# A change to a kernel

A Trainium2 kernel in raw Bass. Each change is traced through the code before it is run; then its result is given, and at the end why.

## The inputs

From the reference program:

~~~python
D_MODEL = 1024
BATCH = 1
SEQ = 128
DEPTH = 4
DEC_BATCH = 1
DEC_SEQ = 128
PAST_LEN = 128
GRID_W = 64
N_MIXERS = 3
N_POOL_LAYERS = (DEPTH + 2) // 3
N_ATTN_LAYERS = (DEPTH + 1) // 3
N_FOURIER_LAYERS = DEPTH // 3
POOL_WINDOWS = (2, 4, 8, 16)
POOL_GROUPS = 4
POOL_CH = D_MODEL // POOL_GROUPS
HEAD_DIM = 64
N_HEADS = D_MODEL // HEAD_DIM
WIN_ROWS = 8
WIN_COLS = 16
FOURIER_GROUPS = 4
N_EXPERTS = 16
N_EXPERT_GROUPS = 4
EXPERTS_PER_GROUP = N_EXPERTS // N_EXPERT_GROUPS
TOP_K = 2
D_EXPERT = 512
EPS = 1e-6
ATTN_SCALE = HEAD_DIM ** -0.5
kernel_name = 'hybrid_pool_natten_fourier_moe_dit_step'
_drawn_inputs = setup_inputs
def setup_inputs(seed: int = 0) -> dict:
    key = jax.random.key(seed)
    kk = jax.random.split(key, 24)
    D = D_MODEL
    def nrm(k, shape, s):
        return jax.random.normal(k, shape, jnp.float32) * s
    return {
        'x_prompt': nrm(kk[0], (BATCH, SEQ, D), 1.0),
        'x_sample': nrm(kk[1], (DEC_BATCH, DEC_SEQ, D), 1.0),
        'cache_k': nrm(kk[2], (DEC_BATCH, N_ATTN_LAYERS, PAST_LEN, N_HEADS, HEAD_DIM), 1.0),
        'cache_v': nrm(kk[3], (DEC_BATCH, N_ATTN_LAYERS, PAST_LEN, N_HEADS, HEAD_DIM), 1.0),
        'c': nrm(kk[4], (DEC_BATCH, D), 1.0),
        'c_ctx': nrm(kk[5], (D,), 1.0),
        'ada_w': nrm(kk[6], (DEPTH, D, 6 * D), 0.5 * D ** -0.5),
        'ada_b': nrm(kk[7], (DEPTH, 6 * D), 0.01),
        'norm1_g': 1.0 + nrm(kk[8], (DEPTH, D), 0.1),
        'norm2_g': 1.0 + nrm(kk[9], (DEPTH, D), 0.1),
        'pool_w': nrm(kk[10], (N_POOL_LAYERS, POOL_GROUPS, POOL_CH, POOL_CH), POOL_CH ** -0.5),
        'pool_scale': 1.0 + nrm(kk[11], (N_POOL_LAYERS, D), 0.1),
        'attn_wqkv': nrm(kk[12], (N_ATTN_LAYERS, D, 3 * D), D ** -0.5),
        'attn_wo': nrm(kk[13], (N_ATTN_LAYERS, D, D), D ** -0.5),
        'attn_rpb': nrm(kk[14], (N_ATTN_LAYERS, N_HEADS, 2 * WIN_ROWS - 1, 2 * WIN_COLS - 1), 0.1),
        'fourier_w': nrm(kk[15], (N_FOURIER_LAYERS, D, D), D ** -0.5),
        'router_w': nrm(kk[16], (D, N_EXPERTS), D ** -0.5),
        'router_b': nrm(kk[17], (N_EXPERTS,), 0.01),
        'moe_w_gate': nrm(kk[18], (DEPTH, N_EXPERTS, D, D_EXPERT), D ** -0.5),
        'moe_w_up': nrm(kk[19], (DEPTH, N_EXPERTS, D, D_EXPERT), D ** -0.5),
        'moe_w_down': nrm(kk[20], (DEPTH, N_EXPERTS, D_EXPERT, D), D_EXPERT ** -0.5),
        'final_norm_g': 1.0 + nrm(kk[21], (D,), 0.1),
    }
def setup_inputs(seed=0):
    import zlib
    import numpy as np
    out = dict(_drawn_inputs(seed))
    spreads = {}
    factors = {}
    for name, (base, spread) in spreads.items():
        noise = np.random.default_rng([zlib.crc32(name.encode()), seed]).standard_normal(out[name].shape)
        drawn = base * np.exp(spread * noise) if base else spread * noise
        out[name] = __import__('jax').numpy.asarray(drawn.astype(out[name].dtype))
    for name, factor in factors.items():
        out[name] = (out[name] * factor).astype(out[name].dtype)
    return out
~~~

## The kernel

This version passes the check below. Parts that the changes do not touch are left out, as marked.

~~~python
from contextlib import ExitStack
import numpy as np
import concourse.bass as bass
from concourse import mybir
F32 = mybir.dt.float32
F32R = mybir.dt.float32r
I32 = mybir.dt.int32
ALU = mybir.AluOpType
ACT = mybir.ActivationFunctionType
AX_X = mybir.AxisListType.X
P = 128
D = 1024
DB = D // P
SEQ = 128
NSEQ = 2
T = NSEQ * SEQ
DEPTH = 4
# ... lines 18 to 20 left out
E = 16
GROUP = 4
NG = E // GROUP
# ... lines 24 to 32 left out
KINDS = [l % 3 for l in range(DEPTH)]
HALF = D // 2
RING = 12
UNIT = 2048
THIRDS = 3
# ... lines 38 to 49 left out
]
FILLS = {1: (3, [4, 5, 8, 8]), 2: (9, [0, 1, 5, 5]), 3: (11, [0, 1, 3, 4])}
GROUP_UNITS = [
    (kind, e, h)
    for block, e in (("gu", 0), ("gu", 1), ("dn", 0), ("gu", 2), ("gu", 3), ("dn", 1), ("dn", 2), ("dn", 3))
    for kind, h in ([("gate", 0), ("up", 0), ("gate", 1), ("up", 1)] if block == "gu" else [("dn", 0), ("dn", 1)])
]
# ... lines 57 to 66 stand in the diff
    return 16 * sum(1 for of in SIDES[:l + 1] if side in of.values())
UNIT_AT, EXPERTS_AT, FIRST_OF_LAYER = {}, [], []
_n = 0
for _l in range(DEPTH):
    FIRST_OF_LAYER.append(_n)
    for _u in BEFORE_EXPERTS[_l]:
        UNIT_AT[_u] = _n
        _n += 1
    EXPERTS_AT.append(_n)
    _n += LAYER_UNITS
# ... lines 77 to 91 stand in the diff
DOWN_BANKS = [B_G, B_Y]
ACTS = 3
GATES_W = 2 * GROUP
TURNED_W = SEQ + GATES_W
HT_BANKS = [[0, 1, 2, B_ACC + 2], [B_ACC, B_ACC + 1, B_ACC + 2, B_ACC + 3]]
POOL_BANKS = [B_ACC + 3, B_ACC + 2, B_ACC, B_ACC + 1]
B_PART, B_LOG, TOKEN_BANKS = 0, B_Y, [B_ACC, B_ACC + 1, B_ACC + 2, B_T]
GATE_BANKS = [[(0, 1, 2, 2), (0, 1, 1, 1)], [(0, 1, 6, 7), (0, 1, 2, 7)], [(0, 1, 2, 3), (0, 1, 2, 7)], [(0, 1, 2, 2), (0, 1, 1, 1)]]
SQUARES = [2, 8, 3, 4, 3, 4, 3, 8, 3]
SQUARES_BY = [sum(SQUARES[:n + 1]) for n in range(2 * DEPTH + 1)]
PIECES = [1, 4, 2, 2, 2, 2, 2, 4, 2]
TURNED_BEFORE = [n - (n > 4) for n in range(2 * DEPTH)]
GROWN_BY = {3 * l + c: 2 * l + c for l in range(DEPTH) for c in (1, 2)}
C_IDENT, C_TRI, C_ONES, C_IOTA, C_SEL = 0, 128, 256, 384, 512
C_LIMITS, C_BEFORE, C_THRESH, C_PARTS, C_END = 1024, 1027, 1043, 1083, 1099
VALS = NSEQ * NG + NSEQ
def host_constants():
    i = np.arange(P)
    base = np.zeros((P, C_END), np.float32)
# ... lines 111 to 121 left out
    j = np.arange(GROUP)
    base[:, C_BEFORE:C_BEFORE + 16] = (j[None, :] < j[:, None]).reshape(1, 16)
    base[:, C_THRESH:C_THRESH + 4 * VALS] = np.concatenate([np.tile(j - 1, NSEQ * NG), np.tile(j - 2, NSEQ)])[None, :]
    base[:, C_PARTS:C_PARTS + E] = i[:, None] % 32 == np.arange(E)[None, :]
    pool = np.zeros((P, 4, P), np.float32)
    for g, win in enumerate((2, 4, 8, 16)):
# ... lines 128 to 138 left out
    half = SEQ // 2
    wn = 2 * np.pi * np.outer(i, i) / SEQ
    four[:, 0:half + 1] = np.cos(wn[:, 0:half + 1]) / np.sqrt(SEQ)
    four[:, half + 1:SEQ] = -np.sin(wn[:, 1:half]) / np.sqrt(SEQ)
# ... lines 143 to 147 left out
def landed(at, l, base):
    return base * 32 + (16 * (at // RING + 1) - 128 * l)
def used(u, l, base):
    return base * NU + (u + 1 - LAYER_UNITS * l)
def build(nc, x_prompt, x_sample, cache_k, cache_v, c, c_ctx, ada_w, ada_b, norm1_g, norm2_g, pool_w,
# ... lines 153 to 156 left out
    with ctx:
        def sb(name, shape, dt=F32, stack=ctx):
            return stack.enter_context(nc.sbuf_tensor(name, shape, dt))
        def sem(name):
            return ctx.enter_context(nc.semaphore(name))
        x = sb("x", [P, NSEQ, D])
        ring = sb("ring", [P, RING, UNIT])
        const = sb("const", [P, C_END])
        mods = sb("mods", [P, DEPTH, 6 * DB, NSEQ])
        amul = sb("amul", [P, DEPTH, 2, DB, NSEQ])
# ... lines 167 to 174 left out
        g2x = sb("g2x", [P, NSEQ, HALF])
        grow = sb("grow", [P, 2, 512])
        rows = sb("rows", [P, 512])
# ... lines 178 to 184 left out
        posx = sb("posx", [P, MAX_ROUNDS * NG + 1, NSEQ, GROUP])
        gx = sb("gx", [P, NG, NSEQ, GROUP])
        rounds = sb("rounds", [P, DEPTH], I32)
        r_sc = sb("r_sc", [P, NSEQ, E])
        r_val = sb("r_val", [P, VALS, GROUP])
        r_ge = sb("r_ge", [P, VALS, 16])
        r_by = sb("r_by", [P, 2, VALS, GROUP])
        r_pair = r_by[:, :, :, :].rearrange("p i n e -> p (i n e)")[:, 0:NSEQ * NG * 6].rearrange("p (n i) -> p n i", i=6)
        mstat = r_ge[:, 0:2, 0:12].rearrange("p a (i n) -> p a i n", i=3)
        r_top = sb("r_top", [P, VALS, GROUP])
# ... lines 195 to 197 left out
        r_pm = sb("r_pm", [P, NSEQ, NG, GROUP])
        r_cnt = sb("r_cnt", [P, 8])
        gslot = sb("gslot", [P, GROUP])
        spare = sb("spare", [P, UNIT])
        gpair = sb("gpair", [P, GROUP, 2])
        idg = sb("idg", [P, NSEQ, TURNED_W], F32R)
        ident = const[:, C_IDENT:C_IDENT + P]
# ... lines 205 to 208 left out
        before = const[:, C_BEFORE:C_BEFORE + 16]
        thresh = const[:, C_THRESH:C_THRESH + 4 * VALS].rearrange("p (n e) -> p n e", e=GROUP)
        parts = const[:, C_PARTS:C_PARTS + E]
        cond = vecs[:, 0:16]
        with ExitStack() as moe:
            hT = sb("hT", [P, DB, T], F32, moe)
            xh = sb("xh", [P, NSEQ, D], F32, moe)
            h_hi = sb("h_hi", [P, NSEQ, D], F32R, moe)
            h_lo = sb("h_lo", [P, NSEQ, D], F32R, moe)
            xg = sb("xg", [P, DB, GROUP, SLOTS], F32, moe)
            onehot = sb("onehot", [P, NSEQ, GROUP, P], F32R, moe)
            onehotT = sb("onehotT", [P, GROUP * NSEQ, TURNED_W], F32R, moe)
# ... lines 221 to 223 left out
        with ExitStack() as moe2:
            sb("moe2_hT", [P, DB, T], F32, moe2)
            y_hi = sb("y_hi", [P, NSEQ, HALF], F32R, moe2)
            y_lo = sb("y_lo", [P, NSEQ, HALF], F32R, moe2)
# ... lines 228 to 255 left out
            sb("last_experts", [P, 13 * D + 64], F32, last)
            gain = sb("gain", [P, D], F32, last)
        with ExitStack() as sd:
            sb("sd_before", [P, 11 * D], F32, sd)
            turned_side = sb("turned_side", [P, UNIT], F32, sd)
        with ExitStack() as bh:
            sb("bh_experts", [P, 13 * D + 64], F32, bh)
# ... lines 263 to 269 stand in the diff
            fsum = sb("fsum", [P, DB, T], F32, fr)
            fsine = sb("fsine", [P, 4, 2 * NSEQ, SEQ // 2], F32, fr)
            sb("fr_more", [P, D], F32, fr)
            fT = sb("fT", [P, DB, T], F32, fr)
            sb("fr_experts", [P, 3 * D + 64], F32, fr)
            kfour = sb("kfour", [P, P + 1024], F32, fr)
        psr = {0: psr_first, DEPTH - 1: grow[:, (DEPTH - 1) % 2, :]}
        part_sums = xh[:, 0, 0:T]
        oT = [o_first[:, b, :] if b < 4 else hT[:, b, :] for b in range(DB)]
        knew = ck
        ps = ctx.enter_context(nc.psum_tensor("ps", [P, 8, 512], F32))
        bias_dram = nc.dram_tensor("bias_rows", [3, P, HEADS], F32, kind="Internal").ap()
        s_vec_in = sem("s_vec_in")
        s_x_in = sem("s_x_in")
        s_rw_in = sem("s_rw_in")
        s_zero = sem("s_zero")
        s_vt = sem("s_vt")
        s_vecs = sem("s_vecs")
        s_cact = sem("s_cact")
        s_slot = [sem(f"s_slot{k}") for k in range(RING)]
        s_side = {side: sem(f"s_side_{side}") for side in sides}
# ... lines 291 to 296 stand in the diff
        s_begun = sem("s_begun")
        s_adat = sem("s_adat")
        s_mod = sem("s_mod")
        s_grow = sem("s_grow")
        s_bc1 = sem("s_bc1")
        s_gb = sem("s_gb")
        s_bc2 = sem("s_bc2")
# ... lines 304 to 350 left out
        s_lg = sem("s_lg")
        s_sig = sem("s_sig")
        s_tok = sem("s_tok")
# ... lines 354 to 363 left out
        s_yf = sem("s_yf")
        s_yh = sem("s_yh")
# ... lines 366 to 386 left out
        SUM_BANKS = [0, 1, 2, B_ACC + 2]
        SPECTRUM_BANKS = [4, 5, 7, 6]
        COS, SIN = SEQ // 2 + 1, SEQ // 2 - 1
        SINES_AT = 2 * NSEQ * COS
# ... lines 391 to 394 left out
        def _(sp):
            def load(at, src):
                sp.dma_start(ring[:, at % RING, :], src).then_inc(s_slot[at % RING], 16)
            def load_wide(at, src):
                sp.dma_start(ring[:, at % RING, :].rearrange("p (b n) -> p b n", n=512), src).then_inc(s_slot[at % RING], 16)
            def room(at, l, base):
                if at >= RING:
                    sp.wait_ge(s_used, used(USE_OF[at - RING], l, base))
            def before_experts(l, base):
                for n, (kind, a, b) in enumerate(BEFORE_EXPERTS[l]):
                    at = place(FIRST_OF_LAYER[l] + n, l)
                    room(at, l, base)
                    if kind == "ada":
                        t = a % THIRDS
                        load(at, ada_w[a // THIRDS, b * P:(b + 1) * P, t * UNIT:(t + 1) * UNIT])
                    elif kind == "pool":
                        sp.dma_start(ring[:, at % RING, :].rearrange("p (g b d) -> p g b d", g=4, b=2),
                                     pool_w[a].rearrange("g (b p) d -> p g b d", p=P)).then_inc(s_slot[at % RING], 16)
                    else:
                        w = {"qkv": attn_wqkv, "wo": attn_wo, "four": fourier_w}[kind][0]
                        load_wide(at, w.rearrange("(b p) n -> p b n", p=P)[:, 4 * b:4 * b + 4, a * 512:(a + 1) * 512])
# ... lines 416 to 443 stand in the diff
                for v, (kind, e, h) in enumerate(GROUP_UNITS):
# ... lines 445 to 457 stand in the diff
                    with sp.Fori(NG, n * NG) as k:
                        group(l, base, k)
                base = sp.snap(base + n * NG)
            for s in range(NSEQ):
                for r in range(2):
                    sp.wait_ge(s_yo, 2 * s + r + 1)
                    cols = slice(r * HALF, (r + 1) * HALF)
                    sp.dma_start((y_prompt, y_sample)[s][0][:, cols], x[:, s, cols]).then_inc(s_out, 16)
            sp.wait_ge(s_out, 64)
        @block.gpsimd
        def _(pool):
# ... lines 469 to 521 left out
            pool.wait_ge(s_behind, DEPTH - 1)
            pool.dma_start(gain[:, :], final_norm_g.partition_broadcast(P)).then_inc(s_kc, 16)
        @block.scalar
        def _(ac):
# ... lines 526 to 539 left out
            def normed_rows(n, src):
                ac.wait_ge(s_ms, n + 1)
                nc.scalar.activation(rt[:, :], ms[:, :], ACT.Sqrt).then_inc(s_rt, 1)
                if n == 2 * DEPTH:
                    return
                ac.wait_ge(s_rs, n + 1)
                for r in range(2):
                    nc.scalar.activation(xh[:, 0, r * HALF:(r + 1) * HALF], src[r], ACT.Copy, scale=rs[:, 0:1]).then_inc(s_xha, 1)
            X_ROWS = [x[:, 0, r * HALF:(r + 1) * HALF] for r in range(2)]
            SUMS = [ps[:, B_ACC + r, :] for r in range(2)]
            def squares_of_sums(l, base):
                ac.wait_ge(s_cmb, base * 4)
                for r in range(2):
                    square(SUMS[r], 0, r, r * HALF, HALF)
                ac.wait_ge(s_xd, 2 * l - 1)
                square(x[:, 1, 0:HALF], 1, 0, 0, HALF)
# ... lines 556 to 558 left out
            def modulated(l, which, n):
                ac.wait_ge(s_mod, 3 * l + (1 if which == 0 else 3))
                for j in (0, 2):
                    ac.wait_ge(s_hp, 4 * TURNED_BEFORE[n] + j + 1)
                    for b in (2 * j, 2 * j + 1):
                        for s in range(NSEQ):
                            at = (b % 2) * T + s * SEQ
                            ins = nc.scalar.activation(hT[:, b, s * SEQ:(s + 1) * SEQ], ps[:, HT_BANKS[n % 2][j], at:at + SEQ],
# ... lines 567 to 569 left out
            def first_gate_rows(l, s):
                for j in range(2):
                    ac.wait_ge(s_bc1, 4 * l + 2 * s + j + 1)
                    nc.scalar.activation(gb[:, s, j * HALF:(j + 1) * HALF], ps[:, GATE_BANKS[l][s][j], :],
# ... lines 574 to 596 left out
            def projected(l):
                for i in range(4):
                    ac.wait_ge(s_xr, XR_BEFORE[l] + i + 1)
                    cc, s = i // 2, i % 2
                    square(x[:, s, cc * HALF:(cc + 1) * HALF], s, cc, cc * HALF, HALF)
            def attention(l, base):
# ... lines 603 to 608 left out
                def blocks(of, b, n):
                    return of[:, b:b + n, :].rearrange("p d t -> p (d t)")
                def exps(hp):
# ... lines 612 to 614 left out
                    for e in range(2):
                        for half, (a, b) in enumerate(((0, P), (P, 3 * P))):
                            nc.scalar.activation(soft[:, hp % 2, e, a:b], ps[:, 6 + e, a:b], ACT.Exp, scale=SCALE,
                                                 bias=mstat[:, hp % 2, 1, 2 * e + half:2 * e + half + 1],
                                                 accum_out=mstat[:, hp % 2, 2, 2 * e + half:2 * e + half + 1]
# ... lines 620 to 664 left out
            def fourier(l):
                for i in range(4):
# ... lines 667 to 670 left out
                    first = bank[:, 0:SINES_AT].rearrange("p (c n) -> p c n", n=COS)
                    for c in range(2 * NSEQ):
                        g, s = 2 * (i // 2) + c // NSEQ, c % NSEQ
                        ends = fT[:, 2 * g + i % 2, s * SEQ:(s + 1) * SEQ].rearrange("p (e n) -> p e n", e=2)[:, :, 0]
                        ins = nc.scalar.activation(ends, first[:, c, 0:COS:COS - 1], ACT.Copy)
# ... lines 676 to 678 left out
            def router(l):
# ... lines 680 to 682 left out
                def high(i):
                    ac.wait_ge(s_tok, 4 * l + i + 1)
# ... lines 685 to 688 left out
                ac.wait_ge(s_lg, l + 1)
# ... lines 690 to 694 left out
            def group(l, it, first):
                it4 = ac.snap(it * 4)
                it8 = ac.snap(it * 8)
                it3 = ac.snap(it * 3)
                for j in range(4):
                    ac.wait_ge(s_ga, it4 + (j + 1))
                    nc.scalar.activation(xg[:, 2 * j:2 * j + 2, :, :].rearrange("p b e s -> p (b e s)"),
                                         ps[:, (B_G, B_T)[j % 2], :], ACT.Copy).then_inc(s_xg, 1)
                def copy_gate_up(e):
                    ac.wait_ge(s_used, used(EXPERTS_AT[l] + AT_IN_GROUP[("up", e, 1)], l, it))
                    nc.scalar.activation(gu[:, :, :], ps[:, B_GU, :].rearrange("p (m j) -> p j m", j=FB),
                                         ACT.Copy).then_inc(s_guc, 1)
                def silu(e):
                    ac.wait_ge(s_turn, it4 + (e + 1))
                    nc.scalar.activation(sg[:, :, :], ps[:, B_T, :].rearrange("p (j c) -> p j c", c=P)[:, :, 0:SLOTS],
                                         ACT.Silu).then_inc(s_silu, 1)
                def high_y(e):
                    if e > 0 or not first:
                        ac.wait_ge(s_cmb, it4 + e)
                    for s in range(NSEQ):
                        ac.wait_ge(s_yf, it8 + (2 * e + s + 1))
                        nc.scalar.activation(y_hi[:, s, :], y[:, s, :], ACT.Copy).then_inc(s_yh, 1)
                copy_gate_up(0)
                for i in range(3):
                    n = min(3, GROUP * NSEQ - 3 * i)
                    ac.wait_ge(s_oht, it3 + (i + 1))
                    nc.scalar.activation(onehotT[:, 3 * i:3 * i + n, :].rearrange("p e t -> p (e t)"),
                                         ps[:, TURNED_BANKS[i], 0:n * TURNED_W], ACT.Copy).then_inc(s_ohs, 1)
                silu(0)
                copy_gate_up(1)
                high_y(0)
                silu(1)
                copy_gate_up(2)
                silu(2)
                copy_gate_up(3)
                silu(3)
                for e in range(1, GROUP):
                    high_y(e)
            base = 0
            for l in range(DEPTH):
# ... lines 735 to 760 left out
                group(l, ac.snap(base + 0), True)
                ac.wait_ge(s_rounds, l + 1)
                n = ac.value_load(rounds[0:1, l:l + 1], min_val=1, max_val=MAX_ROUNDS)
                with ac.Fori(1, n * NG) as k:
                    group(l, ac.snap(base + k), False)
                base = ac.snap(base + n * NG)
                nc.scalar.preload_act_table(ACT.Sqrt)
            squares_of_sums(DEPTH, base)
            normed_rows(2 * DEPTH, None)
        @block.vector
        def _(v):
# ... lines 772 to 778 left out
            v.memset(posx[:, MAX_ROUNDS * NG, :, :], -1.0).then_inc(s_posx, 1)
            for s in range(NSEQ):
                v.tensor_copy(idg[:, s, 0:SEQ], ident).then_inc(s_idg, 1)
            v.memset(grow[:, :, :], 0.0).then_inc(s_y, 2 * GROUP)
# ... lines 783 to 796 left out
            X_ROWS = [x[:, 1, r * HALF:(r + 1) * HALF] for r in range(2)]
            SUMS = [ps[:, B_ACC + 2 + r, :] for r in range(2)]
            def normed_rows():
                for r in range(2):
                    v.tensor_scalar(xh[:, 1, r * HALF:(r + 1) * HALF], X_ROWS[r], rs[:, 1:2], None, ALU.mult).then_inc(s_xhd, 1)
            def new_rows(l, base):
# ... lines 803 to 806 left out
                link(v.scalar_tensor_tensor(xh[:, 1, HALF:D], X_ROWS[1], 1.0, X_ROWS[1], ALU.mult, ALU.mult,
                                            accum_out=ssq[:, 1, 1:2]))
            def modulated(l, which, n):
                v.wait_ge(s_mod, 3 * l + (1 if which == 0 else 3))
                for j in (1, 3):
                    v.wait_ge(s_hp, 4 * TURNED_BEFORE[n] + j + 1)
                    for b in (2 * j, 2 * j + 1):
                        for s in range(NSEQ):
                            at = (b % 2) * T + s * SEQ
                            ins = v.tensor_scalar(hT[:, b, s * SEQ:(s + 1) * SEQ], ps[:, HT_BANKS[n % 2][j], at:at + SEQ],
# ... lines 817 to 819 left out
            def ada_rows(t, l, base):
                v.wait_ge(s_used, used(UNIT_AT[("ada", t, ADA_UNITS - 1)], l, base))
                v.wait_ge(s_adab[t % 2], 64 * (t // 2 + 1))
                v.tensor_tensor(rows[:, :], ps[:, B_ADA, :], adabr[:, t % 2, :], ALU.add).then_inc(s_rows, 1)
                of, cc = t // THIRDS, t % THIRDS
                if cc > 0:
                    v.wait_ge(s_rows, t + 1)
                half = slice(0, 64) if cc == 1 else slice(64, 128)
                if cc == 1 and KINDS[of] == 0:
                    v.wait_ge(s_psr, 32 * (of // 3 + 1))
                    v.tensor_tensor(grow[half, of % 2, :], rows[half, :], psr[of][half, :], ALU.mult).then_inc(s_grow, 1)
                elif cc > 0:
                    v.tensor_copy(grow[half, of % 2, :], rows[half, :]).then_inc(s_grow, 1)
# ... lines 833 to 837 left out
            def ada_mods(t):
                of, cc = t // THIRDS, t % THIRDS
                v.wait_ge(s_adat, t + 1)
                ins = v.tensor_copy(mods[:, of, cc * 16:(cc + 1) * 16, :].rearrange("p (j m) s -> p j m s", j=4),
# ... lines 842 to 844 left out
                else:
                    link(ins)
                    which = cc // 2
                    gain = vecs[:, 16 + which * 32 + of * DB:16 + which * 32 + (of + 1) * DB]
                    v.scalar_tensor_tensor(amul[:, of, which, :, :], mods[:, of, (1 + 3 * which) * DB:(2 + 3 * which) * DB, :], 1.0,
# ... lines 850 to 867 left out
            def projected(l, name, done_before, banks):
                for cc in range(2):
                    cols = slice(cc * HALF, (cc + 1) * HALF)
# ... lines 871 to 876 left out
            def attention(l):
# ... lines 878 to 884 left out
                def blocks(of, b, n):
                    return of[:, b:b + n, :].rearrange("p d t -> p (d t)")
# ... lines 887 to 894 left out
                def normalise(hp):
# ... lines 896 to 898 left out
                    for half, (a, b) in enumerate(((0, P), (P, 3 * P))):
                        r = mstat[:, par, 0, half:4:2].unsqueeze(2).to_broadcast([P, 2, b - a])
# ... lines 901 to 953 left out
            def token_sums(l):
                v.wait_ge(s_mod, 3 * l + 1)
                for j in range(1, 4, 2):
# ... lines 957 to 965 left out
                    first = fsum[:, 2 * j - 2:2 * j + 2, :].rearrange("p b (s n) -> p b s n", s=NSEQ)[:, :, :, 0]
                    v.scalar_tensor_tensor(first, mods[:, l, 2 * j - 2:2 * j + 2, :], SEQ ** 0.5, first, ALU.mult, ALU.add).then_inc(s_f1s, 1)
            def fourier(l):
                def spectrum(i):
                    v.wait_ge(s_f2a, 2 * i + 2)
                    blocks = fT[:, 4 * (i // 2) + i % 2:4 * (i // 2) + i % 2 + 3, :]
                    of = ps[:, SPECTRUM_BANKS[i], 0:SINES_AT].rearrange("p (c n) -> p c n", n=COS)
                    for c in range(2):
                        up = blocks[:, 2 * c, :].rearrange("p (s n) -> p s n", s=NSEQ)
                        cosine, sine = of[:, 2 * c:2 * c + 2, 1:SIN + 1], fsine[:, i, 2 * c:2 * c + 2, 0:SIN]
# ... lines 976 to 993 left out
            def router(l):
# ... lines 995 to 999 left out
                sel = r_val[:, 0:NSEQ * NG, :]
# ... lines 1001 to 1003 left out
                for i in range(3):
                    m = 3 - i
                    ins = v.tensor_tensor(r_pair[:, :, at:at + m], sel[:, :, i:i + 1].to_broadcast([P, NSEQ * NG, m]),
# ... lines 1007 to 1009 left out
                link(v.tensor_reduce(r_val[:, NSEQ * NG:VALS, :].rearrange("p s g -> p (s g)"), r_pair[:, :, :], AX_X, ALU.max))
# ... lines 1011 to 1020 left out
                best = r_top[:, NSEQ * NG:VALS, :].rearrange("p s g -> p (s g)")
                v.tensor_tensor(mask.rearrange("p s (g e) -> p (s g) e", e=GROUP), r_top[:, 0:NSEQ * NG, :],
                                best.unsqueeze(2).to_broadcast([P, NSEQ * NG, GROUP]), ALU.mult).then_inc(s_mask, 1)
# ... lines 1024 to 1031 left out
                def places(r):
                    return v.tensor_scalar(posx[:, r * NG:(r + 1) * NG, :, :], pm.rearrange("p s g e -> p g s e"),
                                           -1.0 - SLOTS * r, None, ALU.add)
                link(places(0))
            def after_first_places(l):
# ... lines 1037 to 1040 left out
                for s in range(NSEQ):
                    ins = v.tensor_scalar(gx[:, :, s, :], r_w[:, s, :].rearrange("p (g e) -> p g e", g=NG),
                                          r_den[:, s:s + 1], None, ALU.mult)
                link(ins)
            def rounds_of(l):
                pm = r_pm[:, :, :, :]
                for r in range(1, MAX_ROUNDS):
                    v.tensor_scalar(posx[:, r * NG:(r + 1) * NG, :, :], pm.rearrange("p s g e -> p g s e"),
# ... lines 1049 to 1055 left out
            for l in range(DEPTH):
# ... lines 1057 to 1107 left out
                def onehots(group, count):
                    pos = posx[:, :, :, :].rearrange("p k s e -> p (k s e)")[:, bass.ds(group * 8, 8)]
# ... lines 1110 to 1113 left out
                def onehots_again(group):
                    pos = posx[:, :, :, :].rearrange("p k s e -> p (k s e)")[:, bass.ds(group * 8, 8)]
# ... lines 1116 to 1118 left out
                def gate_columns(group, count):
                    gate = gx[:, :, :, :].rearrange("p g s e -> p (g s e)")[:, bass.ds(group * 8, 8)].rearrange("p (s e) -> p s e", s=NSEQ)
# ... lines 1121 to 1124 left out
                def group(it, k_next, first):
                    it4 = v.snap(it * 4)
                    it8 = v.snap(it * 8)
                    it3 = v.snap(it * 3)
                    def product(e):
                        v.wait_ge(s_silu, it4 + (e + 1))
                        v.tensor_tensor(acts[:, e % ACTS, :, :], sg[:, :, :],
                                        ps[:, B_T, :].rearrange("p (j c) -> p j c", c=P)[:, :, SLOTS:2 * SLOTS],
                                        ALU.mult).then_inc(s_prod, 1)
                    def output(e):
                        v.wait_ge(s_used, used(EXPERTS_AT[l] + AT_IN_GROUP[("dn", e, 1)], l, it))
                        v.wait_ge(s_y, it8 + (2 * GROUP + 2 * e))
                        for s in range(NSEQ):
                            v.scalar_tensor_tensor(y[:, s, :], ps[:, DOWN_BANKS[e % 2], :], gslot[:, e:e + 1], g2x[:, s, :],
                                                   ALU.mult, ALU.mult).then_inc(s_yf, 1)
                    def low_y(e):
                        if e > 0 or not first:
                            v.wait_ge(s_cmb, it4 + e)
                        for s in range(NSEQ):
                            v.wait_ge(s_yh, it8 + (2 * e + s + 1))
                            v.tensor_tensor(y_lo[:, s, :], y[:, s, :], y_hi[:, s, :].bitcast(F32), ALU.subtract).then_inc(s_y, 1)
                    v.wait_ge(s_ohs, it3 + 3)
                    flat = onehotT[:, :, :].rearrange("p e t -> p (e t)").bitcast(F32)
                    per = NSEQ * TURNED_W + 2
                    of = [bass.AP(tensor=flat.tensor, offset=flat.offset + s * TURNED_W + SEQ, ap=[flat.ap[0], [per, GROUP], [1, 2]])
                          for s in range(NSEQ)]
                    v.tensor_tensor(gpair[:, :, :], of[0], of[1], ALU.add).then_inc(s_gslot, 1)
                    v.wait_ge(s_gslot, it * 2 + 1)
                    v.tensor_tensor(gslot[:, :], gpair[:, :, 0], gpair[:, :, 1], ALU.add).then_inc(s_gslot, 1)
                    onehots(k_next, it + (l + 2))
                    onehots_again(k_next)
                    gate_columns(v.snap(k_next & (NG - 1)), it + (l + 2))
                    v.wait_ge(s_gslot, it * 2 + 2)
                    product(0)
                    output(0)
                    low_y(0)
                    product(1)
                    product(2)
                    output(1)
                    product(3)
                    low_y(1)
                    for e in (2, 3):
                        output(e)
                        low_y(e)
# ... lines 1169 to 1177 left out
                group(v.snap(base + 0), 1, True)
                n = v.value_load(rounds[0:1, l:l + 1], min_val=1, max_val=MAX_ROUNDS)
                with v.Fori(1, n * NG) as k:
                    group(v.snap(base + k), v.snap(k + 1), False)
                bases.append(v.snap(base + n * NG))
            new_rows(DEPTH, bases[DEPTH])
            norm_chain(2 * DEPTH)
            v.wait_ge(s_kc, 64)
            for s in range(NSEQ):
                for r in range(2):
                    cols = slice(r * HALF, (r + 1) * HALF)
                    src = ps[:, B_ACC + r, :] if s == 0 else x[:, s, cols]
# ... lines 1190 to 1192 left out
        def _(pe):
            def unit(u, l, base):
                return passed(place(u, l), l, base)
            def passed(at, l, base):
                pe.wait_ge(s_slot[at % RING], landed(at, l, base))
                return ring[:, at % RING, :]
            def ada(t, a, b, l, base):
                if a == 0 and t > 0:
                    pe.wait_ge(s_mod, t)
                for i in range(a, b):
                    w = unit(UNIT_AT[("ada", t, i)], l, base)
# ... lines 1204 to 1210 left out
            def keep_busy(n):
                for i in range(n):
                    pe.transpose(ps[:, 2, (i % 4) * P:(i % 4 + 1) * P], ident, ident)
            def ada_turn(t):
                pe.wait_ge(s_rows, t + 1)
                for m in range(4):
                    mm = pe.transpose(ps[:, B_ADA, m * P:(m + 1) * P], rows[:, m * P:(m + 1) * P], ident)
                mm.then_inc(s_adat, 1)
            def normed(n, between=None):
                for j in range(4):
# ... lines 1221 to 1223 left out
                    if j == 2 and between is not None:
# ... lines 1225 to 1228 left out
                    for b in (2 * j, 2 * j + 1):
                        for s in range(NSEQ):
                            at = (b % 2) * T + s * SEQ
                            mm = pe.transpose(ps[:, HT_BANKS[n % 2][j], at:at + SEQ], xh[:, s, b * P:(b + 1) * P], ident)
# ... lines 1233 to 1261 left out
            def gates(l, s):
# ... lines 1263 to 1269 left out
            def mixer_pool(l, base):
                j = l // 3
                w = unit(UNIT_AT[("pool", j, 0)], l, base).rearrange("p (g b d) -> p g b d", g=4, b=2)
                for g in range(4):
# ... lines 1274 to 1280 left out
                    for s in range(NSEQ):
                        for b in range(2):
                            mm = pe.matmul(ps[:, POOL_BANKS[g], s * 256:(s + 1) * 256], hT[:, 2 * g + b, s * SEQ:(s + 1) * SEQ],
# ... lines 1284 to 1295 left out
            def project(l, base, name, src, banks, between=None):
                for cc in range(2):
                    if cc == 1 and between is not None:
                        between()
                    for s in range(NSEQ):
                        if (cc, s) == (0, 1):
                            gates(l, 1)
                        if cc == 1:
                            pe.wait_ge(s_g2x, 2 * l + 2)
                        for h in range(2):
                            w = unit(UNIT_AT[(name, cc, h)], l, base)
# ... lines 1307 to 1313 left out
            def attention(l, base):
                def room(i):
# ... lines 1316 to 1318 left out
                    if k is not None:
# ... lines 1320 to 1330 left out
                def weights(cc):
                    return [unit(UNIT_AT[("qkv", cc, h)], l, base) for h in range(2)]
                def by_channel(i, w, n):
                    room(i)
                    for d in range(2):
                        for b in range(DB):
# ... lines 1337 to 1339 left out
                            mm = pe.matmul(ps[:, JOB_BANK[i], d * T:(d + 1) * T], w[b // 4][:, at:at + P], hT[:, b, :],
                                           start=(b == 0), stop=(b == DB - 1))
                    done(i, mm)
                def by_token(i, w, s):
                    room(i)
                    for b in range(DB):
                        at = (b % 4) * 512
                        mm = pe.matmul(ps[:, JOB_BANK[i], :], hT[:, b, s * SEQ:(s + 1) * SEQ], w[b // 4][:, at:at + 512],
                                       start=(b == 0), stop=(b == DB - 1))
                    done(i, mm)
                def turned(i, src):
                    room(i)
                    for n in range(4):
                        mm = pe.transpose(ps[:, JOB_BANK[i], n * P:(n + 1) * P], src[n], ident)
                    done(i, mm)
                def scores(hp):
                    if hp >= 1:
                        pe.wait_ge(s_exp, 4 * hp)
                    for i, (q, keys) in enumerate(((qT[:, hp, 0:SEQ], kT[:, hp, 0:SEQ]), (qT[:, hp, SEQ:T], kT[:, hp, SEQ:T]),
# ... lines 1359 to 1363 left out
                def turn(hp):
# ... lines 1365 to 1367 left out
                    for e in range(2):
                        for i in range(3):
                            mm = pe.transpose(ps[:, e, i * P:(i + 1) * P], soft[:, hp % 2, e, i * P:(i + 1) * P], ident)
                    mm.then_inc(s_pt2, 1)
                def attend(hp):
# ... lines 1373 to 1375 left out
                    for i, (at, values) in enumerate(((0, vtok[:, 0, :]), (SEQ, vtok[:, 1, :]), (SEQ, cv[:, :]))):
# ... lines 1377 to 1388 left out
                for n in range(2):
                    turned(CK_TURNS + n, [ck[:, (4 * n + i) * P:(4 * n + i + 1) * P] for i in range(4)])
                emptied(K0)
                emptied(K0 + 1)
                turned(K_TURN0, [kT[:, i, 0:SEQ] for i in range(4)])
# ... lines 1394 to 1436 left out
                turned(K_TURN1, [kT[:, 4 + i, 0:SEQ] for i in range(4)])
# ... lines 1438 to 1450 left out
                gates(l, 0)
# ... lines 1452 to 1455 left out
            def fourier(l, base):
# ... lines 1457 to 1473 left out
                for i in range(4):
                    pair, d = i // 2, i % 2
                    pe.wait_ge(s_f1s, pair + 1)
                    for part, (at, n, to) in enumerate(((0, COS, 0), (COS, SIN, SINES_AT))):
# ... lines 1478 to 1484 left out
                gates(l, 0)
# ... lines 1486 to 1488 left out
            def router(l, base):
                if l == 0:
                    pe.wait_ge(s_rw_in, 32)
                for b in range(DB):
                    if b % 2 == 0:
                        part_of_h(2 * l + 1, b // 2)
                    mm = pe.matmul(ps[32 * (b % 4):32 * (b % 4 + 1), B_PART, 0:T], rw[:, b, :], hT[:, b, :],
                                   start=(b < 4), stop=(b >= 4))
                mm.then_inc(s_part, 1)
                def by_token(i):
                    s, half = i // 2, i % 2
                    for n in range(4):
                        mm = pe.transpose(ps[:, TOKEN_BANKS[i], n * P:(n + 1) * P], hT[:, 4 * half + n, s * SEQ:(s + 1) * SEQ], ident)
                    mm.then_inc(s_tok, 1)
                by_token(0)
                by_token(1)
                pe.wait_ge(s_g2x, 2 * l + 2)
                pe.wait_ge(s_sums, l + 1)
                for s in range(NSEQ):
                    mm = pe.matmul(ps[:, B_LOG, s * E:(s + 1) * E], part_sums[:, s * SEQ:(s + 1) * SEQ], parts, start=True, stop=True)
                mm.then_inc(s_lg, 1)
# ... lines 1510 to 1516 stand in the diff
                begin(0)
                if l == 0:
                    ada(3, 0, 4, l, base)
                pe.wait_ge(s_mask, l + 1)
                pe.matmul(ps[:, B_LOG, 2 * E:3 * E], tri, r_mask[:, 0, :], start=True, stop=True)
                pe.matmul(ps[:, B_LOG, 3 * E:4 * E], ones, r_mask[:, 0, :], start=True, stop=False)
                pe.matmul(ps[:, B_LOG, 3 * E:4 * E], tri, r_mask[:, 1, :], start=False, stop=True)
                pe.matmul(ps[:, B_LOG, 4 * E:5 * E], ones, r_mask[:, 0, :], start=True, stop=False)
# ... lines 1525 to 1531 stand in the diff
            pe.wait_ge(s_vec_in, 16 * N_VECTOR_LOADS)
            pe.transpose(ps[:, 0, 0:80], vrow[0:80, :], ident[0:80, 0:80]).then_inc(s_vt, 1)
            pe.wait_ge(s_cact, 1)
            def backwards():
                pe.wait_ge(s_kattn, 16)
                pe.wait_ge(s_bias, 16)
                for d in range(3):
                    mm = pe.matmul(ps[:, 7, d * HEADS:(d + 1) * HEADS], rheads[:, d, :], ident[0:32, 0:HEADS], start=True, stop=True)
# ... lines 1540 to 1544 left out
            for l in range(DEPTH):
# ... lines 1546 to 1579 left out
                        normed(2 * l + 1)
                elif KINDS[l] == 1:
                    attention(l, base)
                    normed(2 * l + 1)
                    ada_turn(8)
                else:
                    fourier(l, base)
# ... lines 1587 to 1606 stand in the diff
                        for d in range(2):
                            b = 2 * j + d
                            n2 = 0
                            for h in (h_hi, h_lo):
                                for s in range(NSEQ):
                                    mm = pe.matmul(ps[:, (B_G, B_T)[j % 2], d * 256:(d + 1) * 256], h[:, s, b * P:(b + 1) * P],
# ... lines 1613 to 1615 left out
                    def gate_up(e, h):
                        if e > 0 and h == 0:
                            pe.wait_ge(s_guc, it4 + e)
                        wg, wu = half("gate", e, h), half("up", e, h)
# ... lines 1620 to 1629 left out
                    def turn_onehots():
                        pe.wait_ge(s_oh2, oh)
                        pe.wait_ge(s_xg, it4 + 4)
                        pe.wait_ge(s_idg, oh * 2 + NSEQ)
                        if first:
                            pe.wait_ge(s_rounds, l + 1)
                        for i in range(GROUP * NSEQ):
                            e, s = i // NSEQ, i % NSEQ
# ... lines 1638 to 1644 stand in the diff
                    def turn(e):
                        pe.wait_ge(s_guc, it4 + (e + 1))
                        if e == 0:
                            pe.wait_ge(s_ohs, it3 + 1)
                        else:
                            pe.wait_ge(s_prod, it4 + e)
                        for j in range(FB):
                            mm = pe.transpose(ps[:, B_T, j * P:(j + 1) * P], gu[:, j, :], ident)
                        mm.then_inc(s_turn, 1)
                    def down(e):
# ... lines 1655 to 1661 left out
                        for h in range(2):
                            w = half("dn", e, h)
                            for i in range(2):
                                j = 2 * h + i
                                for r in range(2):
                                    mm = pe.matmul(ps[r * SLOTS:(r + 1) * SLOTS, DOWN_BANKS[e % 2], :], acts[:, e % ACTS, j, :],
                                                   w[:, i * D + r * HALF:i * D + (r + 1) * HALF],
                                                   start=(j == 0), stop=(j == FB - 1))
                            mm.then_inc(s_used, 1)
                    def combine(e, it8, ago=0):
                        for s in range(NSEQ):
                            pe.wait_ge(s_y, it8 + (2 * GROUP * (1 - ago) + 2 * e + s + 1))
                            for of in (y_hi, y_lo):
                                for r in range(2):
                                    part = slice(r * SLOTS, (r + 1) * SLOTS)
                                    mm = pe.matmul(ps[:, B_ACC + 2 * s + r, :], onehotT[part, NSEQ * e + s, 0:SEQ],
                                                   of[part, s, :], start=False, stop=False, skip_group_check=True)
# ... lines 1679 to 1682 left out
                    if not first:
                        combine(GROUP - 1, it8, 1)
# ... lines 1685 to 1696 left out
                    combine(0, it8)
                    gate_up(3, 0)
                    turn(2)
                    gate_up(3, 1)
                    down(1)
                    turn(3)
                    down(2)
                    combine(1, it8)
# ... lines 1705 to 1715 stand in the diff
                combine(GROUP - 1, pe.snap(base * 8), 1)
                if l + 1 < DEPTH:
                    fill(l + 1, 1, base)
                    if l == 2:
                        keep_busy(14)
_INS = ["x_prompt", "x_sample", "cache_k", "cache_v", "c", "c_ctx", "ada_w", "ada_b", "norm1_g", "norm2_g", "pool_w",
        "pool_scale", "attn_wqkv", "attn_wo", "attn_rpb", "fourier_w", "router_w", "router_b", "moe_w_gate", "moe_w_up",
# ... lines 1723 to 1725 left out
def kernel(**inputs):
# ... lines 1727 to 1734 left out
    for name, a in given.items():
        arrays[f"in_{name}_dram"] = a
        args.append(nc.dram_tensor(f"in_{name}_dram", a.shape, _mybir.dt.from_np(a.dtype), kind="ExternalInput").ap())
    for i, (shape, dtype) in enumerate(_OUTS):
        dt = _mybir.dt.from_np(_np.dtype(dtype))
        args.append(nc.dram_tensor(f"out_{i}_dram", shape, dt, kind="ExternalOutput").ap())
# ... lines 1741 to 1743 left out
~~~

## The check

Each version is built for the chip and then run in the instruction-level simulator with its race detector on. The run must end, and the outputs must be finite and agree with the reference within bounds. A version can fail by a data race, a semaphore race, a deadlock, NaN or inf, wrong values, a read of memory that it has not written, or a refusal by the build. The simulator fills memory that was never written with NaN and refuses most reads of bytes that still belong to an earlier tile.

## Change 1, to the kernel above

~~~diff
--- before.py
+++ after.py
@@ -57,10 +57,11 @@
 NU = len(GROUP_UNITS)
 AT_IN_GROUP = {u: i for i, u in enumerate(GROUP_UNITS)}
 LAYER_UNITS = NG * NU
-SIDES = [{0: "spare", 7: "rows", 9: "channels"}] + [
-    {0: "spare", 1: "gates", 2: "turned", 3: "behind", 7: "rows", 9: "channels"}] * (DEPTH - 1)
-SIDE_UNITS = [{GROUP_UNITS[i]: side for i, side in of.items()} for of in SIDES]
-RING_UNITS = [[i for i in range(NU) if i not in of] for of in SIDES]
+PEELED = 3
+EARLY = [{7: "rows"}] + [{1: "gates", 2: "turned", 7: "rows"}] * (DEPTH - 1)
+LATE = [{44: "spare", 54: "channels", 64: "x"}] + [
+    {34: "behind", 44: "spare", 54: "channels", 64: "x"}] * (DEPTH - 1)
+SIDES = [{**EARLY[l], **LATE[l]} for l in range(DEPTH)]
 SIDES_BEFORE = [sum(len(of) for of in SIDES[:l]) for l in range(DEPTH + 1)]
 AHEAD_OF_SIDES = 8
 def side_landed(side, l):
@@ -77,15 +78,11 @@
 def place(u, l):
     v = u - EXPERTS_AT[l]
     return u - SIDES_BEFORE[l] - sum(1 for i in SIDES[l] if i < v)
-def place_later(u, l):
-    return u - SIDES_BEFORE[l + 1]
 USE_OF = {}
 for _l in range(DEPTH):
-    for _u in range(FIRST_OF_LAYER[_l], EXPERTS_AT[_l] + NU):
+    for _u in range(FIRST_OF_LAYER[_l], EXPERTS_AT[_l] + LAYER_UNITS):
         if _u - EXPERTS_AT[_l] not in SIDES[_l]:
             USE_OF[place(_u, _l)] = _u
-    for _u in range(EXPERTS_AT[_l] + NU, EXPERTS_AT[_l] + LAYER_UNITS):
-        USE_OF[place_later(_u, _l)] = _u
 B_GU, B_T, B_Y, B_G, B_ACC = 0, 1, 2, 3, 4
 B_ADA = B_G
 TURNED_BANKS = [B_T, B_Y, B_G]
@@ -263,7 +260,7 @@
             behind = sb("behind", [P, UNIT], F32, bh)
         sides = {"gates": gb[:, :, :].rearrange("p s d -> p (s d)"), "turned": turned_side[:, :], "behind": behind[:, :],
                  "spare": spare[:, :], "rows": xh[:, :, :].rearrange("p s d -> p (s d)"),
-                 "channels": hT[:, :, :].rearrange("p b t -> p (b t)")}
+                 "channels": hT[:, :, :].rearrange("p b t -> p (b t)"), "x": x[:, :, :].rearrange("p s d -> p (s d)")}
         with ExitStack() as fr:
             sb("fr_hT", [P, DB, T], F32, fr)
             sb("fr_xh", [P, NSEQ, D], F32, fr)
@@ -291,6 +288,7 @@
         s_used = sem("s_used")
         s_behind = sem("s_behind")
         s_issue = sem("s_issue")
+        s_x_held = sem("s_x_held")
         s_adab = [sem(f"s_adab{k}") for k in range(2)]
         s_psr = sem("s_psr")
         s_rows = sem("s_rows")
@@ -416,28 +414,38 @@
             def half(kind, l, e, h):
                 w = {"gate": moe_w_gate, "up": moe_w_up, "dn": moe_w_down}[kind]
                 return w[l, e, :, :].rearrange("(p b) n -> p (b n)", p=P)[:, h * UNIT:(h + 1) * UNIT]
-            def load_side(i, l):
-                kind, e, h = GROUP_UNITS[i]
-                side = SIDES[l][i]
-                sp.dma_start(sides[side], half(kind, l, e, h)).then_inc(s_side[side], 16)
-            def first_group(l, base):
-                load_side(0, l)
-                for n, i in enumerate(RING_UNITS[l]):
+            def load_side(v, l):
+                kind, e, h = GROUP_UNITS[v % NU]
+                side = SIDES[l][v]
+                sp.dma_start(sides[side], half(kind, l, v // NU * GROUP + e, h)).then_inc(s_side[side], 16)
+            def load_late(l):
+                at = {side: v for v, side in LATE[l].items()}
+                if l > 0:
+                    load_side(at["behind"], l)
+                load_side(at["spare"], l)
+                sp.wait_ge(s_lg, l + 1)
+                load_side(7, l)
+                sp.wait_ge(s_tok, 4 * (l + 1))
+                load_side(at["channels"], l)
+                sp.wait_ge(s_x_held, l + 1)
+                load_side(at["x"], l)
+            def first_round(l, base):
+                n = 0
+                for v in range(LAYER_UNITS):
+                    if v in SIDES[l]:
+                        continue
                     if n == AHEAD_OF_SIDES and l > 0:
                         sp.wait_ge(s_xr, 4 * (l + 1))
                         sp.wait_ge(s_kv, 32)
                         load_side(1, l)
                         load_side(2, l)
-                        load_side(3, l)
                     if n == RING:
-                        sp.wait_ge(s_lg, l + 1)
-                        load_side(7, l)
-                        sp.wait_ge(s_tok, 4 * (l + 1))
-                        load_side(9, l)
-                    kind, e, h = GROUP_UNITS[i]
-                    at = place(EXPERTS_AT[l] + i, l)
+                        load_late(l)
+                    kind, e, h = GROUP_UNITS[v % NU]
+                    at = place(EXPERTS_AT[l] + v, l)
                     room(at, l, base)
-                    load(at, half(kind, l, e, h))
+                    load(at, half(kind, l, v // NU * GROUP + e, h))
+                    n += 1
             def group(l, base, k):
                 it = sp.snap(base + k)
                 e0 = sp.snap((k & (NG - 1)) * GROUP)
@@ -445,13 +453,11 @@
                     u = EXPERTS_AT[l] + v
                     sp.wait_ge(s_used, used(u - RING, l, it))
                     sp.sem_inc(s_issue, 1)
-                    load(place_later(u, l), half(kind, l, e0 + e, h))
+                    load(place(u + PEELED * NU, l), half(kind, l, e0 + e, h))
             base = 0
             for l in range(DEPTH):
                 before_experts(l, base)
-                first_group(l, base)
-                with sp.Fori(1, NG) as k:
-                    group(l, base, k)
+                first_round(l, base)
                 sp.wait_ge(s_rounds, l + 1)
                 n = sp.value_load(rounds[0:1, l:l + 1], min_val=1, max_val=MAX_ROUNDS)
                 with sp.If(n > 1):
@@ -1510,7 +1516,7 @@
                 by_token(2)
                 by_token(3)
                 def begin(i):
-                    pe.matmul(ps[:, B_ACC + i, :], ident, x[:, i // 2, (i % 2) * HALF:(i % 2 + 1) * HALF],
+                    return pe.matmul(ps[:, B_ACC + i, :], ident, x[:, i // 2, (i % 2) * HALF:(i % 2 + 1) * HALF],
                               start=True, stop=False, skip_group_check=True)
                 begin(3)
                 pe.wait_ge(s_tlo, 4 * l + 1)
@@ -1525,7 +1531,7 @@
                 pe.matmul(ps[:, B_LOG, 4 * E:5 * E], ones, r_mask[:, 1, :], start=False, stop=True).then_inc(s_pos, 1)
                 pe.wait_ge(s_tlo, 4 * l + 3)
                 begin(1)
-                begin(2)
+                begin(2).then_inc(s_x_held, 1)
                 if l == 0:
                     pe.wait_ge(s_begun, 1)
                 pe.wait_ge(s_tlo, 4 * l + 4)
@@ -1587,20 +1593,24 @@
                     normed(2 * l + 1)
                     ada_turn(10)
                 router(l, base)
-                def group(it, g, first):
+                def group(it, k):
+                    first = k == 0
                     it4 = pe.snap(it * 4)
                     it8 = pe.snap(it * 8)
                     it3 = pe.snap(it * 3)
                     oh = pe.snap(it + (l + 1))
                     def half(kind, e, h):
-                        u = EXPERTS_AT[l] + AT_IN_GROUP[(kind, e, h)]
-                        if not first:
-                            return passed(place_later(u, l), l, it)
-                        if (kind, e, h) in SIDE_UNITS[l]:
-                            side = SIDE_UNITS[l][(kind, e, h)]
+                        v = (PEELED if k is None else k) * NU + AT_IN_GROUP[(kind, e, h)]
+                        u = EXPERTS_AT[l] + v
+                        if k is None:
+                            at = place(u, l)
+                            pe.wait_ge(s_slot[at % RING], landed(at, l, it) - 32 * PEELED)
+                            return ring[:, at % RING, :]
+                        if v in SIDES[l]:
+                            side = SIDES[l][v]
                             pe.wait_ge(s_side[side], side_landed(side, l))
                             return sides[side]
-                        return unit(u, l, it)
+                        return unit(u, l, base)
                     def gather(j):
                         if j >= 2:
                             pe.wait_ge(s_xg, it4 + (j - 1))
@@ -1638,7 +1648,7 @@
                             at2 = (i % 3) * TURNED_W
                             mm = pe.matmul(ps[:, TURNED_BANKS[i // 3], at2:at2 + TURNED_W], onehot[:, s, e, :], idg[:, s, :],
                                            start=True, stop=True)
-                            if i == 0 and first and l > 0:
+                            if i == 0 and k == 2 and l > 0:
                                 mm.then_inc(s_behind, 1)
                             if i % 3 == 2 or i == GROUP * NSEQ - 1:
                                 mm.then_inc(s_oht, 1)
@@ -1705,11 +1715,13 @@
                     down(3)
                     combine(2, it8)
                     return combine
-                combine = group(pe.snap(base + 0), 0, True)
+                combine = group(pe.snap(base + 0), 0)
+                for k in range(1, PEELED):
+                    combine = group(pe.snap(base + k), k)
                 pe.wait_ge(s_rounds, l + 1)
                 n = pe.value_load(rounds[0:1, l:l + 1], min_val=1, max_val=MAX_ROUNDS)
-                with pe.Fori(1, n * NG) as k:
-                    combine = group(pe.snap(base + k), pe.snap(k & (NG - 1)), False)
+                with pe.Fori(PEELED, n * NG) as k:
+                    combine = group(pe.snap(base + k), None)
                 base = pe.snap(base + n * NG)
                 if l + 1 < DEPTH:
                     fill(l + 1, 0, base)
~~~

### Trace

1. Hunks in order.
- Tables: `PEELED = 3`, `EARLY`, `LATE` and `SIDES` give side buffers to units of groups 0 to 2. `RING_UNITS` and `SIDE_UNITS` go.
- `place_later` goes; `USE_OF` covers all 96 expert units through `place`.
- `sides` gains `"x"`, a view of the residual rows. `s_x_held` and, by the comprehension, `s_side_x` are added.
- SP: `load_side`, `load_late`, `first_round`; the repeat loop uses `place(u + PEELED * NU, l)`; `Fori(1, NG)` goes.
- PE router: `begin` returns its matmul, and `begin(2)` increments `s_x_held`.
- PE group: signature `(it, k)`, a new `half`, `s_behind` moved to `k == 2`, two more peeled groups, `Fori(PEELED, n * NG)`.

2. Unit numbering. `GROUP_UNITS` is gu0 at 0-3, gu1 at 4-7, dn0 at 8-9, gu2 at 10-13, gu3 at 14-17, dn1 to dn3 at 18-23, so NU = 24 and LAYER_UNITS = 96. Layer 0 has sides 7, 44, 54, 64 (4); the others add 1, 2, 34 (7). `SIDES_BEFORE` is 0, 4, 11, 18, 25. For v ≥ 65, `place` subtracts `SIDES_BEFORE[l+1]`, exactly the removed `place_later`. The ring positions of a layer are consecutive across sides and across the layer boundary.

3. Does the load order match? `first_round` walks v = 0..95, skips sides and loads `at` consecutively into `at % 12`. The expert is `v // NU * GROUP + e`, which parses as (v//24)*4+e: v = 34 gives group 1, local 10, (gate, 2, 0), expert 6; v = 95 gives expert 15. PE looks up `k * NU + AT_IN_GROUP[...]`, the same number. The contents agree.

4. Landing counts. `landed` = base*32 + 16*(at//12+1) - 128*l. A peeled group calls `unit(u, l, base)` with the layer's base, and `at` now contains k*24, so each group advances a slot by 2 loads, minus the sides counted in `place`. In the loop, k = 3: (base+3)*32 - 96 = base*32, plus 16*(at//12+1) with `at` at v = 72..95, so the count is right. At k = 4 the wait is 32 higher, and SP's repeat group has put two more loads in every slot. At k = 7 it is 128 higher, one whole extra round. The next layer's base has grown by 4n, giving 128n - 128 beyond its own positions. These agree.

5. Could the constant go negative and make a wait trivial? For layer 3, `at` ≥ 288 + 72 - 25 = 335 even before the pre-expert units are counted. The constant is then at least 448 - 384 - 96 = -32, but it is added to it*32 with it ≥ 15, so the sum is large. For layer 0 it is at least 16*(68//12+1) - 96 = 0 plus 96 from it*32. No wait is vacuous.

6. Room in the ring. `room` waits for `used(USE_OF[at - 12], l, base)`. Layer 1, v = 35: the unit twelve ring positions earlier is v = 22 (23 to 33 are eleven ring units and 34 is skipped). PE counts `s_used` for every unit, sides included, and `used` counts u + 1 in unit numbers, so the wait is for 22's own use. Across a boundary the last twelve units are 84..95, all in the ring. The repeat loop waits for `used(u - RING, l, it)`: at k = 4, v = 0 that is unit 84 of the first round, and no side lies in between. Each slot is therefore overwritten only after its reader, and its semaphore has one DMA in flight.

7. Deadlock in `load_late`? It runs at n = 12, which for l > 0 is v = 15. Issued so far are the ring units of v = 0..14 and sides 1, 2. It waits for `s_lg`, then `s_tok` 4(l+1), then `s_x_held` l+1. All come from the router on PE, ahead of any expert unit. In layer 0 `ada(3, 0, 4, ...)` stands between `begin(0)` and `begin(2)`; its units are fetched before experts, so SP is not needed. Unit 7 is issued before the `s_x_held` wait. After that SP resumes and PE finds unit 15 in time. At n = 8, `s_xr` 4(l+1) needs only the mixer's units, already issued. No cycle shows in the printed lines.

8. Rounds and SP. SP loads v = 84..95 with waits for 72..83, which PE uses inside `Fori(PEELED, ...)`. PE enters that after `s_rounds`, set by the vector engine without SP. ACT and DVE still split as 1 + Fori(1, ...), but the per-group semaphore values use `it` and are identical however PE is peeled: `it4`, `it8`, `it3`, `oh` are snapped from base + k. `first` is k == 0 only, so groups 1 and 2 perform `combine(GROUP - 1, it8, 1)` as the loop did. The loop variable k does not leak, since `half` reads the parameter. Parameter `g` has no printed use; the unprinted group lines cannot be checked.

9. The riskiest buffer: x. It holds 2*1024 floats per partition, exactly UNIT. The fetch overwrites the residual; are all readers finished? The accumulator seeds are `begin(3)`, `begin(0)`, `begin(1)`, `begin(2)`; the last one signals. The Trainium skill's TensorE page says matmuls complete in program order, so the increment covers all four. The squares and the `xh` scaling by ACT and DVE read x earlier and feed the transposes, hence hT, hence this router on PE; they are ordered through that chain.

10. Who touches x afterwards? PE reads it at v = 64, group 2, local 16, (gate, 3, 1), after `side_landed("x", l)` = 16*(l+1). The residual is already in banks 4 to 7, and the next layer's rows come from those sums: `squares_of_sums` waits for `s_cmb` base*4, later on PE than unit 64. The DVE lines writing x in `new_rows` are left out; the printed final reads x for s = 1 after `new_rows(DEPTH)`. The final combine follows unit 64 on PE in the last layer too.

11. hT ("channels"), now v = 54, local 6 of group 2. Its fetch waits for all four token transposes, with `mm.then_inc(s_tok, 1)` on each last transpose, and the router matmuls are earlier. `moe2_hT` pads that region, so `y_hi` and `y_lo` do not start there. They lie over xh, where unit 7 is still consumed before dn0 and so before the first y. Whether an unprinted buffer lies over hT during groups 1 and 2 is not visible.

12. "behind", now v = 34 in group 1 at `gate_up(2, 0)`. Its region is also kfour's and gain's (all after 13*D + 64). The release moved to the first `turn_onehots` matmul of group 2, later on PE, still once per layer for l > 0, so `pool.wait_ge(s_behind, DEPTH - 1)` is met at 3. Pool's other waits are left out; a later increment could only block if Pool owed work to something ahead of it, and the printed group dependencies name ACT, DVE and SP's loads, not Pool.

13. "spare" moves from unit 0 to 44. Its refill follows room waits that reach into the new layer, past the old unit 44. "turned" and "gates" keep units 2 and 1, read before `turn_onehots` lets ACT write `onehotT`. `s_behind` on i == 0 does not coincide with the `i % 3 == 2` increment, so no matmul carries two.

14. Legality: the x view is F32 like the ring; DMA to SBUF and PE reading SBUF are allowed. No SBUF tensor is added, and two semaphores are; the total is not visible. `s_issue` is incremented less often, and no printed line waits on it.

15. Weighing: numbering, landing counts, reuse waits and releases all agree with hand-run values. The riskiest new access is the weight DMA into x, closed by `begin(2).then_inc(s_x_held, 1)` with `sp.wait_ge(s_x_held, l + 1)`. The remaining doubt lies in unprinted Pool waits and overlays. The forecast is that the version passes.

Verdict before the run: it passes the check (chance of passing: 83 in 100).

### Result

The version passed the check. It also gave the right result on a Trainium2 chip.

## Why change 1 passed

A near version failed with a data race:

~~~text
RaceCondition: Single-core race (core 0)
WRITE(y_hi) without proper synchronization with prior op WRITE(xh) that updates s_side_rows to 16, but this WRITE only waited on s_side_rows >= 0. The prior op is SDMA packets on HWDGE queue of SP (qSPDynamicHW) engines 0,1,2,3,4,5,6,7,8,9,10,11,12,13,14,15 (#42 on engine 0).
Prior Instruction I-124 :  SP DMACopy wait:S[s_lg]>=1 out=[dt.float32@xh_set:[[2048, 128], [1, 2048]]] in=[dt.float32@in_moe_w_gate_dram_set+4196352:[[4096, 128], [1, 2048]]] queue=qSPDynamicHW mode=Copy oob_is_err=True cce_op=AluOpType.bypass single_packet=False ant_dge_precooked=True  update:S[s_side_rows]+=16
[cut]
~~~

From that version to this one:

~~~diff
--- before.py
+++ after.py
@@ -59,7 +59,7 @@
 LAYER_UNITS = NG * NU
 PEELED = 3
-EARLY = [{}] + [{1: "gates", 2: "turned"}] * (DEPTH - 1)
-LATE = [{42: "spare", 50: "rows", 58: "channels", 66: "x"}] + [
-    {32: "behind", 42: "spare", 50: "rows", 58: "channels", 66: "x"}] * (DEPTH - 1)
+EARLY = [{7: "rows"}] + [{1: "gates", 2: "turned", 7: "rows"}] * (DEPTH - 1)
+LATE = [{44: "spare", 54: "channels", 64: "x"}] + [
+    {34: "behind", 44: "spare", 54: "channels", 64: "x"}] * (DEPTH - 1)
 SIDES = [{**EARLY[l], **LATE[l]} for l in range(DEPTH)]
 SIDES_BEFORE = [sum(len(of) for of in SIDES[:l]) for l in range(DEPTH + 1)]
@@ -425,5 +425,5 @@
                 load_side(at["spare"], l)
                 sp.wait_ge(s_lg, l + 1)
-                load_side(at["rows"], l)
+                load_side(7, l)
                 sp.wait_ge(s_tok, 4 * (l + 1))
                 load_side(at["channels"], l)
@@ -438,6 +438,6 @@
                         sp.wait_ge(s_xr, 4 * (l + 1))
                         sp.wait_ge(s_kv, 32)
-                        for v2 in EARLY[l]:
-                            load_side(v2, l)
+                        load_side(1, l)
+                        load_side(2, l)
                     if n == RING:
                         load_late(l)
~~~

The easiest place to break is `xh`. SP fetches a weight unit into it as soon as `s_lg` is met, and `y_hi` lies over the same bytes. The rule comes from code and message: the fetched unit must be consumed before the first write of `y_hi`, which itself never waits on `s_side_rows`.

In this version `EARLY` keeps `7: "rows"`, group 0's (up, 1, 1). PE waits for `side_landed` in `half`, uses unit 7, then dn0 at 8 and 9. `output(0)` waits for unit 9's `s_used`, and `high_y(0)` waits for `s_yf`. So the first `y_hi` write follows both the landing and the read.

The near version had `50: "rows"`, local 2 of group 2. Its DMA I-124 waits on `s_lg` >= 1 and reads from 4196352 = 8 * 524288 + 2048, which is expert 8, gate, second half: unit 50. PE waits for that landing only in group 2, while ACT writes `y_hi` from group 0 on. Hence "only waited on s_side_rows >= 0". The `load_side(at["rows"], l)` line took its unit from that table.

The new fetch into `x` is held by `begin(2).then_inc(s_x_held, 1)` and `sp.wait_ge(s_x_held, l + 1)`. The Trainium skill's TensorE page has matmuls complete in program order, so this covers all four seeds.

The trace in hindsight. The forecast was right. Step 11 decided it: unit 7 is "consumed before dn0 and so before the first y". That is the order the near version lost, though the trace gave it one sentence and ranked `x` as riskier. Step 1 is false in "covers all 96 expert units": `USE_OF` skips `SIDES`, leaving 92 in layer 0 and 89 in each other layer; step 6 uses it correctly. The other recounted numbers hold: `SIDES_BEFORE` 0, 4, 11, 18, 25, the constant -32, unit 22 before 35, and n = 12 at v = 15. Steps 8, 10, 11 and 12 left doubts about omitted group lines, writes of `x`, overlays over `hT` and Pool waits; the pass settles these for the simulated run, and the chip result was also right.

To carry over. When a prefetch borrows an activation buffer, find every tensor laid over those bytes and check that the borrowed unit is consumed before the first write of any of them; moving the unit to a later group can break this with the fetch itself unchanged.
